# A change to a kernel

A Trainium2 kernel in raw Bass. Each change is traced through the code before it is run; then its result is given, and at the end why.

## The inputs

From the reference program:

~~~python
D_MODEL = 2048
BATCH = 1
SEQ = 256
DEPTH = 2
GRID_W = 64
CTX_LEN = 256
N_MIXERS = 2
N_ATTN = (DEPTH + N_MIXERS - 1) // N_MIXERS
N_CONV = DEPTH // N_MIXERS
DIFF_HEADS = 8
HEAD_DIM = 128
V_HEAD_DIM = 2 * HEAD_DIM
QK_WIDTH = DIFF_HEADS * 2 * HEAD_DIM
V_WIDTH = DIFF_HEADS * V_HEAD_DIM
QKV_WIDTH = 2 * QK_WIDTH + V_WIDTH
ROPE_THETA = 10000.0
Q_BLOCK = 128
CONV_W = 3
D_FF = 5632
N_MOD = 6
EPS = 1e-6
kernel_name = "hybrid_diffattn_shortconv_dit_trunk"
_drawn_inputs = setup_inputs
def setup_inputs(seed: int = 0) -> dict:
    key = jax.random.key(seed)
    ks = jax.random.split(key, 24)
    f32 = jnp.float32
    nrm = lambda k, shape, s: jax.random.normal(k, shape, f32) * s
    d = D_MODEL
    return {
        "x": nrm(ks[0], (BATCH, SEQ, d), 1.0),
        "c": nrm(ks[1], (BATCH, d), 1.0),
        "ctx": nrm(ks[2], (BATCH, CTX_LEN, d), 1.0),
        "c_ctx": nrm(ks[3], (d,), 1.0),
        "w_ada": nrm(ks[4], (DEPTH, d, N_MOD * d), 0.5 * d ** -0.5),
        "b_ada": nrm(ks[5], (DEPTH, N_MOD * d), 0.02),
        "attn_w_qkv": nrm(ks[6], (N_ATTN, d, QKV_WIDTH), d ** -0.5),
        "attn_w_o": nrm(ks[7], (N_ATTN, V_WIDTH, d), V_WIDTH ** -0.5),
        "attn_lambda_q1": nrm(ks[8], (N_ATTN, HEAD_DIM), 0.1),
        "attn_lambda_k1": nrm(ks[9], (N_ATTN, HEAD_DIM), 0.1),
        "attn_lambda_q2": nrm(ks[10], (N_ATTN, HEAD_DIM), 0.1),
        "attn_lambda_k2": nrm(ks[11], (N_ATTN, HEAD_DIM), 0.1),
        "attn_subln_gain": 1.0 + nrm(ks[12], (N_ATTN, V_HEAD_DIM), 0.02),
        "sconv_w_in": nrm(ks[13], (N_CONV, d, 3 * d), d ** -0.5),
        "sconv_conv": nrm(ks[14], (N_CONV, CONV_W, d), CONV_W ** -0.5),
        "sconv_w_out": nrm(ks[15], (N_CONV, d, d), d ** -0.5),
        "ffn_w_up": nrm(ks[16], (DEPTH, d, 2 * D_FF), d ** -0.5),
        "ffn_conv": nrm(ks[17], (DEPTH, CONV_W, 2 * D_FF), CONV_W ** -0.5),
        "ffn_w_down": nrm(ks[18], (DEPTH, D_FF, d), D_FF ** -0.5),
        "final_gain": 1.0 + nrm(ks[19], (d,), 0.02),
    }
def setup_inputs(seed=0):
    import zlib
    import numpy as np
    out = dict(_drawn_inputs(seed))
    spreads = {}
    factors = {'attn_lambda_q1': 5.025,
     'attn_lambda_k1': 6.644,
     'attn_lambda_q2': 5.146,
     'attn_lambda_k2': 4.212,
     'attn_subln_gain': 8.0,
     'final_gain': 2.919}
    for name, (base, spread) in spreads.items():
        noise = np.random.default_rng([zlib.crc32(name.encode()), seed]).standard_normal(out[name].shape)
        drawn = base * np.exp(spread * noise) if base else spread * noise
        out[name] = __import__('jax').numpy.asarray(drawn.astype(out[name].dtype))
    for name, factor in factors.items():
        out[name] = (out[name] * factor).astype(out[name].dtype)
    return out
~~~

## The kernel

This version passes the check below. Parts that the changes do not touch are left out, as marked.

~~~python
import concourse.bass as bass
from concourse import mybir
from contextlib import ExitStack
import math
F32 = mybir.dt.float32
F32R = mybir.dt.float32r
ACT = mybir.ActivationFunctionType
ALU = mybir.AluOpType
AX_X = mybir.AxisListType.X
P = 128
D = 2048
T = 256
KT = D // P
HEADS = 8
QK = 2048
D_FF = 5632
FT = D_FF // P
GRID_W = 64
HEAD_DIM = 128
# ... lines 20 to 22 left out
SLAB = 256
RING = 4
KU = 4
ADA_COLS = 512
# ... lines 27 to 31 left out
UNITS, SLABS = {}, {}
_u = _s = 0
for _name, (_slabs, _units) in PHASES.items():
    UNITS[_name], SLABS[_name] = _u, _s
# ... lines 36 to 39 left out
SCONV = 246 + 3 * 88
VECS = 246 + 3 * 88 + 3 * 16 + 3 * 88
SH1, SC1, G1, SH2, SC2, G2 = (16 * n for n in range(6))
# ... lines 43 to 46 left out
def program(nc, x, c, ctx_in, c_ctx, w_ada, b_ada, w_qkv, w_o, lq1, lk1, lq2, lk2, subln, w_in, conv_in,
            w_out, w_up, conv_ffn, w_down, final_gain, ident_in, rope_cos_in, rope_sin_in, out):
    tiles = lambda w: w.rearrange("(t p) n -> p t n", p=P)
    qkv_w, o_w, in_w, out_w = tiles(w_qkv[0]), tiles(w_o[0]), tiles(w_in[0]), tiles(w_out[0])
    up_w, dn_w = [tiles(w_up[l]) for l in range(2)], [tiles(w_down[l]) for l in range(2)]
    ada_w = [tiles(w_ada[l]) for l in range(2)]
# ... lines 53 to 55 left out
    with ExitStack() as scope:
        KB = 1024
        start = (nc.sbuf_base + 63) // 64 * 64
        at_x = start
        at_u = at_x + 32 * KB
        at_res = at_u + 96 * KB
        at_raw = at_res + 16 * KB
        at_hi = at_raw + 16 * KB
        at_lo = at_hi + 16 * KB
        at_ada = at_lo + 16 * KB
        at_small = at_ada + 10 * KB
        small = [at_small]
        def at(name, shape, dt, offset):
            return nc.alloc_sbuf_tensor_at(name, shape, dt, offset=offset)
# ... lines 70 to 77 left out
        xs = at("xs", [P, KT, 2 * T], F32R, at_x)
        res = at("res", [P, KT, T], F32, at_res)
        raw = at("raw", [P, RING, KU, SLAB], F32, at_raw)
        w_hi = at("w_hi", [P, RING, KU, SLAB], F32R, at_hi)
        w_lo = at("w_lo", [P, RING, KU, SLAB], F32R, at_lo)
        ada_ring = at("ada_ring", [P, 2, 2, ADA_COLS], F32, at_ada)
        ada_sum = at("ada_sum", [P, ADA_COLS], F32, at_ada + 8 * KB)
        ada_sum_b = at("ada_sum_b", [P, ADA_COLS], F32, at_res + 6 * KB)
        ada_ring_kv = at("ada_ring_kv", [P, 2, 2, ADA_COLS], F32, at_res + 8 * KB)
        ada_slot = lambda n: ada_ring[:, n, :, :] if n < ADA_SLOTS else ada_ring_kv[:, n - ADA_SLOTS, :, :]
        x_tok = at("x_tok", [P, 2, D], F32, at_u)
        ctx_tok = at("ctx_tok", [P, 2, D], F32, at_u + 16 * KB)
        xn_l = at("xn_l", [P, KT, T], F32, at_res)
# ... lines 91 to 97 stand in the diff
        cs = at("cs", [P, KT, 2 * T], F32R, at_u + 64 * KB)
        attn = at_u + 64 * KB
        probs = at("probs", [P, 2, 512], F32, attn)
        a_t = at("a_t", [P, 2, 512], F32, attn + 4 * KB)
        q_head = at("q_head", [P, 2, 2, T], F32, attn + 8 * KB)
        o_feat = at("o_feat", [P, 2, T], F32, attn + 12 * KB)
        o_square = at("o_square", [P, T], F32, attn + 14 * KB)
        o_rows = at("o_rows", [P, 2, 2, T], F32, attn + 16 * KB)
        heads_out = at("heads_out", [P, KT, 2 * T], F32R, at_u)
# ... lines 107 to 119 left out
        ones = little("ones", [P, P])
        vec = little("vec", [P, VECS])
        cond = little("cond", [P, 2, KT])
        ctx_mod = little("ctx_mod", [P, 32])
# ... lines 124 to 127 left out
        lam_prod = little("lam_prod", [P, 2])
        lam_exp = little("lam_exp", [P, 2])
# ... lines 130 to 138 left out
        o_rstd = little("o_rstd", [P, 2, HEADS])
        assert small[0] <= nc.sbuf_usable_end, (small[0], nc.sbuf_usable_end)
        ps = scope.enter_context(nc.psum_tensor("ps", [P, 8, 512], F32))
        sem = lambda name: scope.enter_context(nc.semaphore(name))
        vecs_loaded, ident_loaded, x_loaded, ctx_loaded = sem("vecs_loaded"), sem("ident_loaded"), sem("x_loaded"), sem("ctx_loaded")
# ... lines 144 to 155 stand in the diff
        hi_made, lo_made, w_used = sem("hi_made"), sem("lo_made"), sem("w_used")
        ada_full = [sem(f"ada_full{n}") for n in range(ADA_SLOTS_KV)]
        ada_step, ada_reduced, ada_added = sem("ada_step"), sem("ada_reduced"), sem("ada_added")
        a_copied, acc_read = sem("a_copied"), sem("acc_read")
        ctx_copied, ctx_read = sem("ctx_copied"), sem("ctx_read")
        xs_ready = sem("xs_ready")
        rot_made, rope_part, rope_done = sem("rot_made"), sem("rope_part"), sem("rope_done")
        taps_mid, taps_first, taps_done = sem("taps_mid"), sem("taps_first"), sem("taps_done")
        silu_made, gated, act_hi_made, act_made = sem("silu_made"), sem("gated"), sem("act_hi_made"), sem("act_made")
        gx_made, z_mul, z_hi_made, z_made = sem("gx_made"), sem("z_mul"), sem("z_hi_made"), sem("z_made")
        res_made, sq_made, sq_added, sq_used = sem("res_made"), sem("sq_made"), sem("sq_added"), sem("sq_used")
        var_made, inv_made, rstd_made, xm_made, xh_made, xh_hi = (
            sem("var_made"), sem("inv_made"), sem("rstd_made"), sem("xm_made"), sem("xh_made"), sem("xh_hi"))
        scores_made, max_made, neg_made, exp_done = sem("scores_made"), sem("max_made"), sem("neg_made"), sem("exp_done")
        sum_inv, lam_scaled, p1_scaled, a_made = sem("sum_inv"), sem("lam_scaled"), sem("p1_scaled"), sem("a_made")
        at_made, at_copied, o_made, o_copied, o_squared = (
            sem("at_made"), sem("at_copied"), sem("o_made"), sem("o_copied"), sem("o_squared"))
        o_var, o_inverted, o_root, o_normed, o_turned, o_gained, o_hi = (
            sem("o_var"), sem("o_inverted"), sem("o_root"), sem("o_normed"), sem("o_turned"), sem("o_gained"), sem("o_hi"))
        xt_turned, xt_kept, xt_loaded = sem("xt_turned"), sem("xt_kept"), sem("xt_loaded")
        fin_gained, fin_turned, fin_kept, fin_stored = sem("fin_gained"), sem("fin_turned"), sem("fin_kept"), sem("fin_stored")
        fin_scaled = [sem("fin_scaled0"), sem("fin_scaled1")]
        block = scope.enter_context(nc.Block())
        def wait(eng, s, n):
            if isinstance(n, int) and n <= 0:
                return
            eng.wait_ge(s, n)
        def loop(eng, n, body):
            body(0)
            if n > 1:
                with eng.Fori(1, n) as i:
                    body(i)
# ... lines 188 to 192 left out
        def o_loop(eng, body):
            body(1)
            with eng.Fori(2, 4) as i:
                body(i)
        def up_loop(eng, body):
            body(0, True)
            with eng.Fori(1, 4) as i:
                body(i, True)
            with eng.Fori(4, FT // 4) as i:
# ... lines 202 to 226 stand in the diff
                        load(s + UNITS[phase] // 4, k, w, 4 * k, 4, s * SLAB + base)
            def up(phase, w):
                with sp.Fori(0, FT // 2) as j:
                    for h in range(2):
                        for k in range(4):
                            load(2 * j + (UNITS[phase] // 4 + h), k, w, 4 * k, 4, j * SLAB + h * D_FF)
            def down(phase, w):
                with sp.Fori(0, 8) as s:
# ... lines 235 to 253 left out
            for t in range(2):
                sp.wait_ge(fin_scaled[t], 1)
                sp.dma_start(out_rows[:, t, :], out_tok[:, t, :]).then_inc(fin_stored, 16)
            sp.wait_ge(fin_stored, 32)
        @block.gpsimd
        def _(pool):
# ... lines 260 to 266 stand in the diff
                                   ada_w[layer][:, 2 * q:2 * q + 2, bass.ds(col, ADA_COLS)]
                                   ).then_inc(ada_full[q % slots], 16)
                    if isinstance(j, int) and q == 3:
                        pool.dma_start(rope_cos[:, :], rope_cos_in).then_inc(rope_loaded, 16)
                        pool.dma_start(rope_sin[:, :], rope_sin_in).then_inc(rope_loaded, 16)
            loop(pool, 16, lambda j: ada_slab(j, 0, j * ADA_COLS + ADA_FIRST * ADA_COLS, ADA_SLOTS_KV))
            pool.wait_ge(w_used, UNITS["o"])
            pool.dma_start(x_again[:, :, :], x_rows).then_inc(xt_loaded, 16)
            with pool.Fori(16, 40) as j:
                ada_slab(j, 1, j * ADA_COLS + (-16 * ADA_COLS))
        @block.scalar
        def _(se):
# ... lines 279 to 288 left out
            for dst, src in loads:
                se.dma_start(dst, src).then_inc(vecs_loaded, 16)
            assert len(loads) == 19
            se.dma_start(x_tok[:, :, :], x_rows).then_inc(x_loaded, 16)
            se.dma_start(ctx_tok[:, :, :], ctx_rows).then_inc(ctx_loaded, 16)
            se.wait_ge(vecs_made, 1)
            nc.scalar.activation(cond[:, :, :], vec[:, COND:COND + 32].rearrange("p (c k) -> p c k", c=2), ACT.Silu).then_inc(cond_made, 1)
            se.wait_ge(lam_summed, 1)
            nc.scalar.activation(lam_exp[:, :], ps[:, 6, 0:2], ACT.Exp).then_inc(lam_exped, 1)
            for n, (loaded, tok) in enumerate(((x_loaded, x_tok), (ctx_loaded, ctx_tok))):
                se.wait_ge(loaded, 16)
                for t in range(2):
                    wait(se, rows_squared, 2 * n + t)
                    nc.scalar.activation(squares[:, :], tok[:, t, :], ACT.Square,
# ... lines 303 to 331 stand in the diff
                else:
                    se.wait_ge(w_used, per_slab * s + (UNITS[phase] + per_slab))
                nc.scalar.activation(dst, ps[:, bank:bank + 2, 0:T], ACT.Copy).then_inc(a_copied, 1)
            def rotate(n):
                se.wait_ge(acc_read, n + 1)
                for d in range(4):
                    last = nc.scalar.activation(rot[32 * d:32 * d + 32, :, :], y_qk[32 * (d ^ 1):32 * (d ^ 1) + 32, :, :], ACT.Copy)
                last.then_inc(rot_made, 1)
            def k_point(k, s, h):
                if k == 2:
                    se.wait_ge(w_used, 4 * s + (UNITS["k"] + 4))
                    nc.scalar.activation(k_t[:, bass.ds(2 * s, 2), T:2 * T], ps[:, 2:4, 0:T], ACT.Copy).then_inc(ctx_copied, 1)
                    wait(se, rope_done, s)
# ... lines 345 to 354 left out
            def res_point(k, phase, s, h, n_res, per_slab=4):
                if k == 2:
                    wait(se, res_made, s + n_res)
                    copy_a(phase, s, 2 * h, y[:, :, :], per_slab)
                if k == 3:
                    se.wait_ge(res_made, s + (n_res + 1))
                    wait(se, sq_added, s + n_res)
# ... lines 362 to 364 left out
            def gained(s):
                wait(se, fin_turned, s)
                for m in range(2):
                    last = nc.scalar.activation(part_a[:, m, :], res[:, bass.ds(2 * s + m, 1), :], ACT.Copy,
                                                scale=vec[:, bass.ds(2 * s + (FGAIN + m), 1)])
# ... lines 370 to 374 left out
            def norm_tail(n_norm, table):
                se.wait_ge(inv_made, n_norm + 1)
                nc.scalar.activation(part_c[:, 1, :], part_c[:, 0, :], ACT.Sqrt).then_inc(rstd_made, 1)
                def two(i):
                    for b, part in ((0, part_a), (1, part_b)):
                        n = 2 * i + b
                        se.wait_ge(xm_made, n + (8 * n_norm + 1))
                        for m in range(2):
                            last = nc.scalar.activation(part[:, m, :], part[:, m, :], ACT.Identity,
                                                        scale=vec[:, bass.ds(2 * n + (table + 16 + m), 1)],
                                                        bias=vec[:, bass.ds(2 * n + (table + m), 1)])
                        last.then_inc(xh_made, 1)
                        se.wait_ge(xh_made, n + (8 * n_norm + 1))
                        nc.scalar.activation(xs[:, bass.ds(2 * n, 2), 0:T], part[:, :, :], ACT.Copy).then_inc(xh_hi, 1)
                with se.Fori(0, 4) as i:
                    two(i)
            def up_copy(phase, j, which, h):
                wait(se, taps_done, 2 * j + (TAPS[phase] + which))
                copy_a(phase, 2 * j + which, 2 * h, y[:, :, :])
            def up_mid(phase, j, which, part):
                se.wait_ge(acc_read, 2 * j + (SLABS[phase] + which + 1))
                for m in range(2):
                    last = nc.scalar.activation(part[:, m, :], y[:, m, :], ACT.Copy,
                                                scale=vec[:, bass.ds(2 * j + tap_column(phase, which, m, 1), 1)])
# ... lines 399 to 402 left out
            def up_hi(phase, j):
                se.wait_ge(gated, j + (PAIRS[phase] + 1))
                nc.scalar.activation(act[:, bass.ds(2 * j, 2), 0:T], part_a[:, :, :], ACT.Copy).then_inc(act_hi_made, 1)
            def g_point(k, phase, j, h):
                if k == 2:
                    up_copy(phase, j, 0, h)
                if k == 3:
                    wait(se, act_made, j + PAIRS[phase])
# ... lines 411 to 414 left out
                if k == 2:
                    up_copy(phase, j, 1, h)
                if k == 3:
                    up_mid(phase, j, 1, part_b)
            first = lambda i, h: isinstance(i, int) and i == 0 and h == 0
# ... lines 420 to 426 stand in the diff
            def v_pair(i):
                for h in range(2):
                    for k in range(4):
                        hi(2 * i + (UNITS["v"] // 4 + h), k)
                        if first(i, h):
# ... lines 432 to 434 left out
            loop(se, 4, v_pair)
            def exponentials(h, t):
                n = 2 * h + t
                se.wait_ge(neg_made, n + 1)
                wait(se, at_made, n)
# ... lines 440 to 442 left out
            def keep_a(h, t):
                n = 2 * h + t
                se.wait_ge(at_made, n + 1)
                wait(se, o_made, n - 1)
                nc.scalar.activation(a_t[:, t, :], ps[:, 6, :], ACT.Copy).then_inc(at_copied, 1)
            def square_o(h, parity):
                for t in range(2):
                    n = 2 * h + t
                    se.wait_ge(o_copied, n + 1)
                    wait(se, o_squared, n)
# ... lines 453 to 457 left out
            def gain(h):
                se.wait_ge(o_turned, h + 1)
                se.wait_ge(xs_ready, h + 8)
# ... lines 461 to 464 left out
                nc.scalar.activation(heads_out[:, bass.ds(2 * h, 2), 0:T], o_feat[:, :, :], ACT.Copy).then_inc(o_hi, 1)
# ... lines 466 to 561 left out
            def sin_point(k, j, h, which):
# ... lines 563 to 566 left out
                elif which == 1:
# ... lines 568 to 570 left out
                    if k == 3:
                        se.wait_ge(gx_made, j + 1)
                        wait(se, z_mul, j)
                        for m in range(2):
                            last = nc.scalar.activation(part_b[:, m, :], y[:, m, :], ACT.Copy,
                                                        scale=vec[:, bass.ds(2 * j + (SCONV + 16 + m), 1)])
# ... lines 577 to 620 left out
            nc.scalar.activation(out_tok[:, 1, :], out_tok[:, 1, :], ACT.Copy, scale=row_rstd[:, 1:2]).then_inc(fin_scaled[1], 1)
        @block.vector
        def _(ve):
# ... lines 624 to 630 left out
            last.then_inc(vecs_made, 1)
            ve.wait_ge(vecs_made, 1)
# ... lines 633 to 638 left out
            nc.vector.tensor_tensor(lam_prod[:, :], lam4[:, 0, :], lam4[:, 1, :], ALU.mult).then_inc(lam_multiplied, 1)
            nc.vector.tensor_scalar(gain_o[:, :], vec[:, SUBLN:SUBLN + 2], 1.0 - LAM_INIT, None, ALU.mult)
            ve.wait_ge(plus_one, 1)
            nc.vector.tensor_copy(ctx_mod[:, :], vec[:, 0:32]).then_inc(plus_one, 1)
            ve.wait_ge(lam_exped, 1)
            nc.vector.tensor_tensor(neg_lam[:, :], lam_exp[:, 1:2], lam_exp[:, 0:1], ALU.subtract).then_inc(lam_part, 1)
            ve.wait_ge(lam_part, 1)
            nc.vector.tensor_scalar(neg_lam[:, :], neg_lam[:, :], LAM_INIT, None, ALU.subtract).then_inc(lam_made, 1)
            ve.wait_ge(rows_squared, 4)
            nc.vector.tensor_scalar(row_var[:, :], row_sum[:, :], 1.0 / D, EPS, ALU.mult, ALU.add).then_inc(rows_var, 1)
            ve.wait_ge(rows_var, 1)
            nc.vector.reciprocal(row_inv[:, :], row_var[:, :]).then_inc(rows_inv, 1)
            ve.wait_ge(rows_rstd, 1)
            for n, tok in enumerate((x_tok, ctx_tok)):
# ... lines 653 to 684 stand in the diff
                    ve.wait_ge(ada_full[slot], 32 * j + 16 * (q // ADA_SLOTS_KV + 1))
                else:
                    slot = q % ADA_SLOTS
                    ve.wait_ge(ada_full[slot], 64 * j + 16 * (q // ADA_SLOTS + 1 - 32))
                for b in range(2):
                    t = 2 * q + b
                    w, scalar = ada_slot(slot)[:, b, :], cond[:, 0, t:t + 1]
                    if t == 0:
                        wait(ve, ada_reduced, j + (1 - buffers))
                        nc.vector.tensor_scalar(sums[:, :], w, scalar, None, ALU.mult).then_inc(ada_step, 1)
                    else:
                        ve.wait_ge(ada_step, 16 * j + t)
                        nc.vector.scalar_tensor_tensor(out=sums[:, :], in0=w, scalar=scalar, in1=sums[:, :],
                                                       op0=ALU.mult, op1=ALU.add).then_inc(ada_step, 1)
            def ada_add(j):
                ve.wait_ge(ada_reduced, j + 1)
                v = vec[:, bass.ds(4 * j + 4 * ADA_FIRST, 4)]
                nc.vector.tensor_tensor(v, v, ps[:, 6, 0:4], ALU.add).then_inc(ada_added, 1)
# ... lines 703 to 721 left out
            def add_b(n, bank, dst):
                ve.wait_ge(a_copied, n + 1)
                nc.vector.tensor_tensor(dst, dst, ps[:, bank:bank + 2, T:2 * T], ALU.add).then_inc(acc_read, 1)
# ... lines 725 to 767 left out
            def norm_tail(n_norm):
# ... lines 769 to 783 left out
                with ve.Fori(0, 3) as i:
                    for b in range(2):
                        low(2 * i + b, b)
                        ve.wait_ge(xs_ready, 2 * i + (8 * n_norm + 16 + b + 1))
# ... lines 788 to 814 left out
            def gate_pair(phase, j):
# ... lines 816 to 818 left out
                nc.vector.tensor_tensor(part_a[:, :, :], part_a[:, :, :], part_b[:, :, :], ALU.mult).then_inc(gated, 1)
            def low_pair(phase, j):
                ve.wait_ge(act_hi_made, j + (PAIRS[phase] + 1))
                nc.vector.tensor_tensor(act[:, bass.ds(2 * j, 2), T:2 * T], part_a[:, :, :], act[:, bass.ds(2 * j, 2), 0:T],
                                        ALU.subtract).then_inc(act_made, 1)
            first = lambda i, h: isinstance(i, int) and i == 0 and h == 0
# ... lines 825 to 831 stand in the diff
            loop(ve, 4, k_pair)
            def v_pair(i):
                for h in range(2):
                    for k in range(4):
                        lo(2 * i + (UNITS["v"] // 4 + h), k)
                        if first(i, h):
# ... lines 838 to 842 left out
            def row_max(h, t):
# ... lines 844 to 847 left out
                nc.vector.tensor_scalar(s_neg[:, :], s_max[:, :], -SCALE, None, ALU.mult).then_inc(neg_made, 1)
            def combine(h, t):
# ... lines 850 to 853 left out
                nc.vector.tensor_scalar(s_lam[:, :], s_inv[:, 1:2], neg_lam[:, 0:1], None, ALU.mult).then_inc(lam_scaled, 1)
                ve.wait_ge(lam_scaled, n + 1)
                nc.vector.tensor_scalar(probs[:, 1, :], probs[:, 1, :], s_lam[:, 0:1], None, ALU.mult).then_inc(p1_scaled, 1)
                ve.wait_ge(p1_scaled, n + 1)
                nc.vector.scalar_tensor_tensor(out=probs[:, 0, :], in0=probs[:, 0, :], scalar=s_inv[:, 0:1],
                                               in1=probs[:, 1, :], op0=ALU.mult, op1=ALU.add).then_inc(a_made, 1)
            def keep_o(h, t, parity):
                ve.wait_ge(o_made, 2 * h + (t + 1))
                if t == 0:
                    wait(ve, o_turned, h - 1)
                nc.vector.tensor_copy(o_rows[:, parity, t, :], ps[:, 7, 0:T]).then_inc(o_copied, 1)
            def invert(h):
                ve.wait_ge(o_squared, 2 * h + 2)
                v = o_sum[:, :, bass.ds(h, 1)]
                nc.vector.tensor_scalar(v, v, 1.0 / T, EPS, ALU.mult, ALU.add).then_inc(o_var, 1)
# ... lines 869 to 1052 left out
            nc.vector.tensor_scalar(out_tok[:, 0, :], out_tok[:, 0, :], row_rstd[:, 0:1], None, ALU.mult).then_inc(fin_scaled[0], 1)
        @block.tensor
        def _(pe):
            mm = nc.tensor.matmul
            pe.wait_ge(ident_loaded, 16)
            pe.wait_ge(vecs_loaded, 16 * 19)
            for tile, n in enumerate((128, 118, 104, 104, 104, 88, 88, 88)):
                last = nc.tensor.transpose(ps[:, tile // 4, 128 * (tile % 4):128 * (tile % 4) + n], vec_rows[0:n, tile, :], ident[0:n, 0:n])
            last.then_inc(vecs_turned, 1)
            pe.wait_ge(ones_made, 1)
# ... lines 1063 to 1102 stand in the diff
                    for m in range(2):
                        cols = slice(P * m, P * m + P)
                        mm(ps[:, bank + m, :], w_hi[:, slot, t, cols], src[:, tile + t, :],
                           start=(is_first and t == 0), stop=False)
                        last = mm(ps[:, bank + m, 0:T], w_lo[:, slot, t, cols], src[:, tile + t, 0:T],
                                  start=False, stop=(is_last and t == n_tiles - 1))
                last.then_inc(w_used, 1)
            def ada_reduce(j, sums=ada_sum):
                pe.wait_ge(ada_step, 16 * j + 16)
                wait(pe, ada_added, j)
# ... lines 1113 to 1115 left out
            def ada_in_pair(phase, i, h, k):
                if h == 0 and k == 0 and not (isinstance(i, int) and phase == "k"):
# ... lines 1118 to 1120 left out
            def sum_squares(n_norm):
                pe.wait_ge(sq_added, 8 * (n_norm + 1))
                for m in range(2):
                    last = mm(ps[:, 7, 0:T], ones[:, :], part_b[:, m, :], start=(m == 0), stop=(m == 1))
                last.then_inc(sq_used, 1)
# ... lines 1126 to 1145 stand in the diff
                for h in range(2):
                    if first(i, h):
                        pe.wait_ge(acc_read, SLABS["v"] - 1)
                        pe.wait_ge(ctx_read, SLABS["v"])
                    for k in range(4):
                        pe.wait_ge(lo_made, 8 * i + (UNITS["v"] + 4 * h + k + 1))
                        for src, bank in ((xs, 4 * h), (cs, 2)):
                            if src is cs and k == 0 and not first(i, h):
# ... lines 1154 to 1161 left out
                        last.then_inc(w_used, 1)
                        ada_in_pair("v", i, h, k)
            loop(pe, 4, v_pair)
            def scores(h, t, parity):
# ... lines 1166 to 1168 left out
                wait(pe, exp_done, 2 * n)
# ... lines 1170 to 1172 left out
            def turn_a(h, t):
                n = 2 * h + t
                pe.wait_ge(a_made, n + 1)
                wait(pe, at_copied, n)
# ... lines 1177 to 1179 left out
            def weigh(h, t):
                n = 2 * h + t
                pe.wait_ge(at_copied, n + 1)
                wait(pe, o_copied, n)
# ... lines 1184 to 1361 left out
def _rope_tables(np):
    half = HEAD_DIM // 2
    inv = (1.0 / (np.float32(10000.0) ** (np.arange(0, half, 2, dtype=np.float32) / np.float32(half)))).astype(np.float32)
    row = np.repeat(np.arange(T // GRID_W, dtype=np.float32), GRID_W)
    col = np.tile(np.arange(GRID_W, dtype=np.float32), T // GRID_W)
# ... lines 1367 to 1390 left out
~~~

## The check

Each version is built for the chip and then run in the instruction-level simulator with its race detector on. The run must end, and the outputs must be finite and agree with the reference within bounds. A version can fail by a data race, a semaphore race, a deadlock, NaN or inf, wrong values, a read of memory that it has not written, or a refusal by the build. The simulator fills memory that was never written with NaN and refuses most reads of bytes that still belong to an earlier tile.

## Change 1, to the kernel above

~~~diff
--- before.py
+++ after.py
@@ -91,7 +91,9 @@
         xn_c = at("xn_c", [P, KT, T], F32, at_u + 32 * KB)
         start_ring = at("start_ring", [P, 4, 2, ADA_COLS], F32, at_u + 48 * KB)
         vec_rows = at("vec_rows", [P, 8, P], F32, at_hi)
-        mod_rows = at("mod_rows", [2, 2, ADA_COLS], F32, at_hi + 4 * KB)
+        mod_rows = at("mod_rows", [2, 2, ADA_COLS], F32, at_ada + 4 * KB)
+        sums_ring = at("sums_ring", [P, 4, 2, ADA_COLS], F32, at_u)
+        start_sum = at("start_sum", [P, 2, ADA_COLS], F32, at_ada)
         squares = at("squares", [P, D], F32, at_lo)
         k_t = at("k_t", [P, 2 * HEADS, 2 * T], F32, at_u)
         v_rows = at("v_rows", [P, 4, D], F32, at_u + 32 * KB)
@@ -144,12 +146,14 @@
         rope_loaded = sem("rope_loaded")
         start_full = [sem(f"start_full{n}") for n in range(4)]
         start_used = sem("start_used")
+        sums_full = [sem(f"sums_full{n}") for n in range(4)]
+        start_step, start_reduced = sem("start_step"), sem("start_reduced")
         ones_made, vecs_turned, vecs_made, plus_one = sem("ones_made"), sem("vecs_turned"), sem("vecs_made"), sem("plus_one")
         cond_made, lam_multiplied, lam_summed, lam_exped, lam_part, lam_made = (
             sem("cond_made"), sem("lam_multiplied"), sem("lam_summed"), sem("lam_exped"), sem("lam_part"), sem("lam_made"))
         rows_squared, rows_var, rows_inv, rows_rstd, rows_normed = (
             sem("rows_squared"), sem("rows_var"), sem("rows_inv"), sem("rows_rstd"), sem("rows_normed"))
-        xn_turned, xn_kept = sem("xn_turned"), sem("xn_kept")
+        xn_turned, xn_kept, ctx_kept = sem("xn_turned"), sem("xn_kept"), sem("ctx_kept")
         mod_copied, mod_turned, mod_made, h_made, h_hi = (
             sem("mod_copied"), sem("mod_turned"), sem("mod_made"), sem("h_made"), sem("h_hi"))
         raw_full = [sem(f"raw_full{n}") for n in range(RING)]
@@ -202,25 +206,33 @@
                 body(i, False)
         @block.sync
         def _(sp):
-            def first_modulation(g, back=0):
-                for half, first in ((0, SC1 * P), (1, SH1 * P)):
-                    for q in range(8):
-                        n = 16 * g + (8 * half + q - 16 * back)
-                        wait(sp, start_used, n - 3)
-                        sp.dma_start(start_ring[:, q % 4, :, :],
-                                     ada_w[0][:, 2 * q:2 * q + 2, bass.ds(g * ADA_COLS + (first - back * ADA_COLS), ADA_COLS)]
-                                     ).then_inc(start_full[q % 4], 16)
-            first_modulation(0)
-            with sp.Fori(2, 5) as g:
-                first_modulation(g, 1)
+            def ada_rows(q, col):
+                return ada_w[0][:, 2 * q:2 * q + 2, col:col + ADA_COLS]
+            def to_multiply(n, q, col):
+                wait(sp, start_used, n - 3)
+                sp.dma_start(start_ring[:, q % 4, :, :], ada_rows(q, col)).then_inc(start_full[q % 4], 16)
+            def to_sum(n, q, col):
+                wait(sp, start_step, 4 * (n - 3))
+                sp.dma_start(sums_ring[:, q % 4, :, :], ada_rows(q, col)).then_inc(sums_full[q % 4], 16)
             def load(quad, slot, w, tile, n_tiles, col):
                 wait(sp, lo_made, 4 * quad + slot - 3)
                 sp.dma_start(raw[:, slot, 0:n_tiles, :], w[:, tile:tile + n_tiles, bass.ds(col, SLAB)]
                              ).then_inc(raw_full[slot], 16)
-            def k_slab(s):
+            def k_unit(s, k):
+                load(s + UNITS["k"] // 4, k, qkv_w, 4 * k, 4, s * SLAB + QK)
+            for b, col in enumerate((SC1, SH1)):
+                for q in range(8):
+                    to_multiply(8 * b + q, q, col * P)
+            sp.wait_ge(xn_turned, 8)
+            for g in range(1, 4):
+                for q in range(8):
+                    to_sum(8 * (g - 1) + q, q, SC1 * P + g * ADA_COLS)
+                    to_multiply(8 * (g + 1) + q, q, SH1 * P + g * ADA_COLS)
+                k_unit(0, g - 1)
+            k_unit(0, 3)
+            with sp.Fori(1, 8) as s:
                 for k in range(4):
-                    load(s + UNITS["k"] // 4, k, qkv_w, 4 * k, 4, s * SLAB + QK)
-            loop(sp, 8, k_slab)
+                    k_unit(s, k)
             def plain(phase, w, base):
                 with sp.Fori(0, 8) as s:
                     for k in range(4):
@@ -260,7 +272,7 @@
             nc.gpsimd.memset(ones[:, :], 1.0).then_inc(ones_made, 1)
             def ada_slab(j, layer, col, slots=ADA_SLOTS):
                 for q in range(8):
-                    if isinstance(j, int) and q == 2:
+                    if isinstance(j, int) and q == 0:
                         pool.wait_ge(xs_ready, 8)
                     wait(pool, ada_step, 16 * j + (2 * q + 2 - 2 * slots))
                     pool.dma_start(ada_slot(q % slots),
@@ -303,29 +315,38 @@
                                          accum_out=row_sum[:, 2 * n + t:2 * n + t + 1]).then_inc(rows_squared, 1)
             se.wait_ge(rows_inv, 1)
             nc.scalar.activation(row_rstd[:, :], row_inv[:, :], ACT.Sqrt).then_inc(rows_rstd, 1)
-            def first_modulation(g):
-                for b in range(2):
-                    n = 2 * g + b
-                    wait(se, start_used, 8 * n + 8)
-                    wait(se, mod_turned, n - 1)
-                    nc.scalar.activation(mod_rows[:, b, :], ps[0:2, 2 + b, :], ACT.Copy).then_inc(mod_copied, 1)
+            def copy_rows(b, n, n_used):
+                se.wait_ge(start_used, n_used)
+                wait(se, mod_turned, n)
+                nc.scalar.activation(mod_rows[:, b, :], ps[0:2, 6 + b, :], ACT.Copy).then_inc(mod_copied, 1)
+            def modulate(g):
                 se.wait_ge(mod_made, 2 * g + 2)
-                if isinstance(g, int):
-                    se.wait_ge(xn_kept, 16)
                 for m, (xn, dst) in enumerate(((xn_l, xs), (xn_c, cs))):
                     table = ctx_mod if m else vec
-                    for k in range(4):
-                        last = nc.scalar.activation(
-                            xn[:, bass.ds(4 * g + k, 1), :], xn[:, bass.ds(4 * g + k, 1), :], ACT.Identity,
-                            scale=table[:, bass.ds(4 * g + (SC1 + k), 1)], bias=table[:, bass.ds(4 * g + (SH1 + k), 1)])
+                    for k in range(4 * g, 4 * g + 4):
+                        last = nc.scalar.activation(xn[:, k, :], xn[:, k, :], ACT.Identity,
+                                                    scale=table[:, SC1 + k:SC1 + k + 1], bias=table[:, SH1 + k:SH1 + k + 1])
                     last.then_inc(h_made, 1)
                     se.wait_ge(h_made, 2 * g + (m + 1))
-                    nc.scalar.activation(dst[:, bass.ds(4 * g, 4), 0:T], xn[:, bass.ds(4 * g, 4), :], ACT.Copy).then_inc(h_hi, 1)
-            loop(se, 4, first_modulation)
+                    nc.scalar.activation(dst[:, 4 * g:4 * g + 4, 0:T], xn[:, 4 * g:4 * g + 4, :], ACT.Copy).then_inc(h_hi, 1)
             def hi(quad, slot, n_tiles=KU):
                 se.wait_ge(raw_full[slot], 16 * quad + 16)
                 wait(se, w_used, 4 * quad + slot - 3)
                 nc.scalar.activation(w_hi[:, slot, 0:n_tiles, :], raw[:, slot, 0:n_tiles, :], ACT.Copy).then_inc(hi_made, 1)
+            copy_rows(0, 0, 8)
+            copy_rows(1, 0, 16)
+            for i in range(8):
+                se.wait_ge(xn_turned, 8 + i + 1)
+                nc.scalar.activation(xn_c[:, 2 * i:2 * i + 2, :], ps[:, i % 2, :].rearrange("p (k t) -> p k t", k=2), ACT.Copy
+                                     ).then_inc(ctx_kept, 1)
+            se.wait_ge(xn_kept, 8)
+            se.wait_ge(ctx_kept, 8)
+            modulate(0)
+            for g in range(1, 4):
+                copy_rows(1, g + 1, 8 * g + 16)
+                hi(0, g - 1)
+                modulate(g)
+            hi(0, 3)
             def copy_a(phase, s, bank, dst, per_slab=4):
                 if phase == "o" and isinstance(s, int) and s == 0:
                     se.wait_ge(w_used, UNITS["o"] + O_FIRST.index((0, 3)) + 1)
@@ -420,7 +441,10 @@
             def k_pair(i):
                 for h in range(2):
                     for k in range(4):
-                        hi(2 * i + h, k)
+                        if not isinstance(i, int):
+                            hi(2 * i + h, k)
+                        elif h == 0:
+                            hi(1, k)
                         if not first(i, h):
                             k_point(k, 2 * i + (h - 1), 1 - h)
             loop(se, 4, k_pair)
@@ -653,32 +677,53 @@
                 for t in range(2):
                     nc.vector.tensor_scalar(tok[:, t, :], tok[:, t, :], row_rstd[:, 2 * n + t:2 * n + t + 1], None, ALU.mult
                                             ).then_inc(rows_normed, 1)
-            for n, xn in enumerate((xn_l, xn_c)):
-                def keep(i):
-                    for b in range(2):
-                        ve.wait_ge(xn_turned, 2 * i + (8 * n + b + 1))
-                        nc.vector.tensor_copy(xn[:, bass.ds(4 * i + 2 * b, 2), :],
-                                              ps[:, b, :].rearrange("p (k t) -> p k t", k=2)).then_inc(xn_kept, 1)
-                loop(ve, 4, keep)
+            for i in range(8):
+                ve.wait_ge(xn_turned, i + 1)
+                nc.vector.tensor_copy(xn_l[:, 2 * i:2 * i + 2, :], ps[:, i % 2, :].rearrange("p (k t) -> p k t", k=2)).then_inc(xn_kept, 1)
             ve.wait_ge(plus_one, 2)
-            def first_modulation(g):
-                for b in range(2):
-                    col = (SC1, SH1)[b]
-                    ve.wait_ge(mod_turned, 2 * g + (b + 1))
-                    both = ps[:, 4 + b, 0:8].rearrange("p (k c) -> p c k", c=2)
-                    for m, table in enumerate((vec, ctx_mod)):
-                        v = table[:, bass.ds(4 * g + col, 4)]
-                        last = nc.vector.tensor_tensor(v, v, both[:, m, :], ALU.add)
-                    last.then_inc(mod_made, 1)
+            def add_mod(col, products):
+                for m, table in enumerate((vec, ctx_mod)):
+                    v = table[:, col:col + 4]
+                    last = nc.vector.tensor_tensor(v, v, products[:, m, :], ALU.add)
+                last.then_inc(mod_made, 1)
+            def low_h(g):
                 for m, (xn, dst) in enumerate(((xn_l, xs), (xn_c, cs))):
                     ve.wait_ge(h_hi, 2 * g + (m + 1))
-                    nc.vector.tensor_tensor(dst[:, bass.ds(4 * g, 4), T:2 * T], xn[:, bass.ds(4 * g, 4), :],
-                                            dst[:, bass.ds(4 * g, 4), 0:T], ALU.subtract).then_inc(xs_ready, 1)
-            loop(ve, 4, first_modulation)
+                    nc.vector.tensor_tensor(dst[:, 4 * g:4 * g + 4, T:2 * T], xn[:, 4 * g:4 * g + 4, :],
+                                            dst[:, 4 * g:4 * g + 4, 0:T], ALU.subtract).then_inc(xs_ready, 1)
+            def start_chunk(g, q):
+                ve.wait_ge(sums_full[q % 4], 16 * (2 * (g - 1) + q // 4 + 1))
+                for t in (2 * q, 2 * q + 1):
+                    for m in range(2):
+                        w, scalar = sums_ring[:, q % 4, t % 2, :], cond[:, m, t:t + 1]
+                        if t == 0:
+                            wait(ve, start_reduced, g - 1)
+                            nc.vector.tensor_scalar(start_sum[:, m, :], w, scalar, None, ALU.mult).then_inc(start_step, 1)
+                        else:
+                            ve.wait_ge(start_step, 32 * (g - 1) + 2 * t + m - 1)
+                            nc.vector.scalar_tensor_tensor(out=start_sum[:, m, :], in0=w, scalar=scalar, in1=start_sum[:, m, :],
+                                                           op0=ALU.mult, op1=ALU.add).then_inc(start_step, 1)
             def lo(quad, slot, n_tiles=KU):
                 ve.wait_ge(hi_made, 4 * quad + (slot + 1))
                 nc.vector.tensor_tensor(w_lo[:, slot, 0:n_tiles, :], raw[:, slot, 0:n_tiles, :],
                                         w_hi[:, slot, 0:n_tiles, :], ALU.subtract).then_inc(lo_made, 1)
+            turned = lambda b: ps[:, 4 + b, 0:8].rearrange("p (k c) -> p c k", c=2)
+            for b, col in enumerate((SC1, SH1)):
+                ve.wait_ge(mod_turned, b + 1)
+                add_mod(col, turned(b))
+            for g in range(1, 4):
+                for q in range(4):
+                    start_chunk(g, q)
+                low_h(g - 1)
+                lo(0, g - 1)
+                for q in range(4, 8):
+                    start_chunk(g, q)
+                ve.wait_ge(start_reduced, g)
+                add_mod(SC1 + 4 * g, ps[:, 4, 0:8].rearrange("p (c k) -> p c k", c=2))
+                ve.wait_ge(mod_turned, g + 2)
+                add_mod(SH1 + 4 * g, turned(1))
+            low_h(3)
+            lo(0, 3)
             def ada_chunk(j, q, sums=ada_sum, buffers=1):
                 if buffers == 2:
                     slot = q % ADA_SLOTS_KV
@@ -825,7 +870,10 @@
             def k_pair(i):
                 for h in range(2):
                     for k in range(4):
-                        lo(2 * i + h, k)
+                        if not isinstance(i, int):
+                            lo(2 * i + h, k)
+                        elif h == 0:
+                            lo(1, k)
                         if not first(i, h):
                             k_point(k, 2 * i + (h - 1), 1 - h)
                         ada_in_pair("k", i, h, k)
@@ -1063,40 +1111,67 @@
             pe.wait_ge(lam_multiplied, 1)
             mm(ps[:, 6, 0:2], ones[:, :], lam_prod[:, :], start=True, stop=True).then_inc(lam_summed, 1)
             pe.wait_ge(cond_made, 1)
-            def mod_products(g, b):
-                wait(pe, mod_copied, 2 * g + (b - 1))
+            def mod_products(b, n):
+                wait(pe, mod_copied, n // 8 - 1)
                 for q in range(8):
-                    pe.wait_ge(start_full[q % 4], 64 * g + 16 * (2 * b + q // 4 + 1))
+                    pe.wait_ge(start_full[q % 4], 16 * (n // 4 + q // 4 + 1))
                     for t in range(2):
-                        last = mm(ps[0:2, 2 + b, :], cond[:, :, 2 * q + t], start_ring[:, q % 4, t, :],
+                        last = mm(ps[0:2, 6 + b, :], cond[:, :, 2 * q + t], start_ring[:, q % 4, t, :],
                                   start=(q == 0 and t == 0), stop=(q == 7 and t == 1))
                     last.then_inc(start_used, 1)
-            def mod_turn(n, b):
+            def mod_turn(b, n):
                 pe.wait_ge(mod_copied, n + 1)
-                wait(pe, mod_made, n - 1)
+                wait(pe, mod_made, 2 * n - 2)
                 for t in range(4):
                     last = nc.tensor.transpose(ps[:, 4 + b, 2 * t:2 * t + 2], mod_rows[:, b, P * t:P * t + P], ident[0:2, 0:2])
                 last.then_inc(mod_turned, 1)
-            def first_modulation(g):
-                mod_products(g, 0)
-                if g > 0:
-                    mod_turn(2 * g - 1, 1)
-                mod_products(g, 1)
-                mod_turn(2 * g, 0)
-            first_modulation(0)
-            pe.wait_ge(vecs_made, 1)
-            for n, tok in enumerate((x_tok, ctx_tok)):
+            def turn_tokens(n, tok):
                 pe.wait_ge(rows_normed, 2 * n + 2)
                 for i in range(8):
-                    wait(pe, xn_kept, 8 * n + i - 1)
+                    if n == 0:
+                        wait(pe, xn_kept, i - 1)
+                    elif i < 2:
+                        pe.wait_ge(xn_kept, 7 + i)
+                    else:
+                        pe.wait_ge(ctx_kept, i - 1)
                     for k in range(2):
                         for t in range(2):
                             last = nc.tensor.transpose(ps[:, i % 2, T * k + P * t:T * k + P * t + P],
                                                        tok[:, t, P * (2 * i + k):P * (2 * i + k) + P], ident[:, :])
                     last.then_inc(xn_turned, 1)
+            mod_products(0, 0)
+            pe.wait_ge(vecs_made, 1)
+            turn_tokens(0, x_tok)
+            mod_turn(0, 0)
+            mod_products(1, 8)
+            mod_turn(1, 1)
+            turn_tokens(1, ctx_tok)
+            def k_unit(i, h, k):
+                if h == 0 and isinstance(i, int):
+                    pe.wait_ge(xs_ready, 2 * k + 1)
+                pe.wait_ge(lo_made, 8 * i + (4 * h + k + 1))
+                for src, bank in ((xs, 4 * h), (cs, 2)):
+                    if src is cs and h == 0 and isinstance(i, int):
+                        pe.wait_ge(xs_ready, 2 * k + 2)
+                    if src is cs and k == 0:
+                        wait(pe, ctx_read, 2 * i + h)
+                    for t in range(4):
+                        for m in range(2):
+                            cols = slice(P * m, P * m + P)
+                            mm(ps[:, bank + m, :], w_hi[:, k, t, cols], src[:, 4 * k + t, :], start=(k == 0 and t == 0), stop=False)
+                            last = mm(ps[:, bank + m, 0:T], w_lo[:, k, t, cols], src[:, 4 * k + t, 0:T], start=False, stop=(k == 3 and t == 3))
+                last.then_inc(w_used, 1)
             for g in range(1, 4):
-                first_modulation(g)
-            mod_turn(7, 1)
+                mod_products(1, 8 * (g + 1))
+                pe.wait_ge(start_step, 32 * g)
+                pe.wait_ge(mod_made, 2 * g)
+                for m in range(2):
+                    for t in range(4):
+                        last = mm(ps[:, 4, 4 * m + t:4 * m + t + 1], start_sum[:, m, P * t:P * t + P], ones[:, 0:1], start=True, stop=True)
+                last.then_inc(start_reduced, 1)
+                mod_turn(1, g + 1)
+                k_unit(0, 0, g - 1)
+            k_unit(0, 0, 3)
             def unit(quad, slot, bank, src, tile, n_tiles, is_first, is_last):
                 pe.wait_ge(lo_made, 4 * quad + (slot + 1))
                 for t in range(n_tiles):
@@ -1126,20 +1201,13 @@
             first = lambda i, h: isinstance(i, int) and i == 0 and h == 0
             def k_pair(i):
                 for h in range(2):
+                    if first(i, h):
+                        continue
+                    if isinstance(i, int):
+                        pe.wait_ge(mod_made, 8)
                     wait(pe, acc_read, 2 * i + (h - 1))
                     for k in range(4):
-                        if first(i, h):
-                            pe.wait_ge(xs_ready, 2 * (k + 1))
-                        pe.wait_ge(lo_made, 8 * i + (4 * h + k + 1))
-                        for src, bank in ((xs, 4 * h), (cs, 2)):
-                            if src is cs and k == 0:
-                                wait(pe, ctx_read, 2 * i + h)
-                            for t in range(4):
-                                for m in range(2):
-                                    cols = slice(P * m, P * m + P)
-                                    mm(ps[:, bank + m, :], w_hi[:, k, t, cols], src[:, 4 * k + t, :], start=(k == 0 and t == 0), stop=False)
-                                    last = mm(ps[:, bank + m, 0:T], w_lo[:, k, t, cols], src[:, 4 * k + t, 0:T], start=False, stop=(k == 3 and t == 3))
-                        last.then_inc(w_used, 1)
+                        k_unit(i, h, k)
                         ada_in_pair("k", i, h, k)
             loop(pe, 4, k_pair)
             def v_pair(i):
~~~

### Trace

1. The diff, hunk by hunk.
   - Buffers: `mod_rows` moves from `at_hi + 4 KB` to `at_ada + 4 KB`. New `sums_ring` at `at_u` (4·2·512·4 = 16 KiB) and `start_sum` at `at_ada` (4 KiB).
   - Semaphores: `sums_full[0..3]`, `start_step`, `start_reduced`, `ctx_kept` are added.
   - Sync queue: group 0 still goes through `start_ring`. Groups 1 to 3 send scale columns to `sums_ring` and shift columns to `start_ring`, interleaved with the first k slab.
   - Pool: the `xs_ready >= 8` wait moves from q == 2 to q == 0.
   - Scalar: `copy_rows` reads `ps[0:2, 6 + b, :]` instead of banks 2 and 3. It keeps `xn_c`, and `hi(0, 0..3)` is issued early.
   - Vector: `xn_l` only, then `start_chunk`, `low_h`, `lo(0, ..)`.
   - Tensor: `mod_products` writes banks 6 and 7. The token turns are reordered, and a reduction into bank 4 and an early `k_unit(0, 0, ..)` are added.
   - `k_pair` on three engines skips slab 0.

2. SBUF overlays. `sums_ring` covers at_u 0..16 KiB, which is `x_tok`. Its last readers are the eight turns of `turn_tokens(0, x_tok)`, and the sync queue has `sp.wait_ge(xn_turned, 8)` before the first `to_sum`; closed. `k_t` later covers the same bytes. Its first writer shown waits `w_used` 4, which follows `k_unit(0,0,3)`, which follows `lo(0, 3)`, which follows every `start_chunk` on the vector queue; closed.

3. `start_sum` and `mod_rows` occupy 0..4 and 4..8 KiB of `at_ada`, which are `ada_ring` slots 0 and 1. Pool's first write to slot 0 is at j = 0, q = 0, now behind `xs_ready` 8. That count comes from `low_h(3)`, which needs `modulate(3)` and `mod_made` 8, hence the last reduction and the last turn; closed. `w_hi` slot 1 no longer meets `mod_rows`, which is why that moved. `vec_rows` under `w_hi` slot 0 was read before `vecs_turned`. `squares` under `w_lo` was finished before the vector's `rows_squared >= 4` wait.

4. Ring counts. `to_sum(n)` waits `start_step` 4(n-3): n = 4 waits 4, the four steps of chunk 0; n = 23 waits 80, the steps of chunks 0 to 19. The vector waits `sums_full[q % 4]` at 16·(2(g-1) + q//4 + 1): g = 1, q = 0 gives 16; g = 3, q = 7 gives 96, and each slot receives 6 loads. `mod_products(1, 32)` waits 16·(8 + q//4 + 1), ending at 160; 40 loads over 4 slots give 10 each. Agreed.

5. Step counts. In `start_chunk`, t = 1, m = 0 waits 1 and m = 1 waits 2, the previous step of the same half. t = 0 of g = 2 waits `start_reduced` 1. The tensor engine waits `start_step` 32g. Agreed.

6. Can the g loop stall? For g = 1 the tensor engine does `mod_products(1, 16)`, with scalar needing `start_used` 24 and then doing `hi(0, 0)`. The vector's `lo(0, 0)` needs that `hi`, and `modulate(0)` needs only `mod_made` 2 and the kept tokens. Then `start_step` 32, `start_reduced` 1 and `mod_turn(1, 2)` follow, and `k_unit(0,0,0)` needs `lo_made` 1 and `xs_ready` 2. No cycle.

7. Banks 0 to 5. The early k slab writes 0, 1, 2, 3. Banks 0 and 1 were last read for `xn_c`; `xs_ready` 1 follows `ctx_kept` 8 on scalar. Bank 4: the reduction waits `mod_made` 2g, after the vector's previous read. Slab 1 writes 4 and 5 behind `mod_made` 8; closed. The eight one-column products are each `start=True, stop=True`. By the Trainium skill's PSUM page, `first_mm` clears bits and not data, so earlier columns stay.

8. Banks 6 and 7. Does anyone else use bank 6 at this point? The tensor queue has `mm(ps[:, 6, 0:2], ones[:, :], lam_prod[:, :], ...).then_inc(lam_summed, 1)`, then `pe.wait_ge(cond_made, 1)`, then `mod_products(0, 0)`. The reader of the lambda sums is on scalar: `nc.scalar.activation(lam_exp[:, :], ps[:, 6, 0:2], ACT.Exp).then_inc(lam_exped, 1)`.

9. What holds `mod_products(0, 0)` behind that read? Its waits: `wait(pe, mod_copied, 0 // 8 - 1)` is -1, which emits nothing. `start_full[0] >= 16` is a load the sync queue issues first, with `wait(sp, start_used, -3)` emitting nothing. `cond_made >= 1` is raised by the Silu, which stands in front of `se.wait_ge(lam_summed, 1)` and the Exp. Completion of the Silu says nothing about the Exp.

10. Could an earlier tensor wait cover it? `ident_loaded`, `vecs_loaded`, `ones_made` and `lam_multiplied` all precede the lambda product itself, and the Exp waits for that product. `lam_exped` is waited on by the vector shown, with no tensor wait between the product and `mod_products`. These stretches are printed without a gap on both queues.

11. Overlap: the first product writes `ps[0:2, 6, 0:512]` with `start=True`; the Exp reads partitions 0 to 127, columns 0:2. Bytes in partitions 0 and 1 coincide. The same bank and first quadrant are touched by two engines, which the skill's PSUM page gives as a collision needing a semaphore even without shared bytes. With the old banks 2 and 3 the pair did not meet.

12. Is the window real? After the Silu, scalar must still run the Exp. The skill's ScalarE page says a switch to another table set costs about 2.7 µs, and tensor may start as soon as `cond_made` rises. If `ada_rows(0, ..)` has landed by then, the write comes before or during the read. In any case no semaphore orders the two.

13. Remaining use of banks 6 and 7: `copy_rows(0, 0, 8)` waits `start_used` 8. The `mod_products(1, 16)` overwrite of bank 7 waits `mod_copied` 1 only, but `mod_turn(1, 1)` earlier on the same queue waited `mod_copied` 2; for g = 2, `mod_turn(1, 2)` waited 3. Closed. `ada_reduce` on bank 6 comes after `ada_step`, which follows pool's `xs_ready` 8.

14. Weighing: the overlays, ring counts and queue order hold. The one fault is the move of the scale products into bank 6, whose lambda sums scalar has still to read, with only `cond_made` between. A corrupted lambda is a possible later consequence, but the unordered write and read come first, near the start of the run. The forecast is a data race on PSUM bank 6.

Verdict before the run: it fails with a data race (chance of passing: 4 in 100).

### Result

The version failed with a data race.

~~~text
PsumBankConflict: PSUM bank conflict (core 0): Activation READ(ps) and the earlier PE WRITE(ps) both use PSUM bank 6, partitions 0-31, and nothing orders them: the earlier instruction is PE instruction #17 and engine Activation is only synchronized with PE instructions through #9.
Prior Instruction I-9914 :  PE Matmult out=[dt.float32@ps_set+3072:[[4096, 2], [1, 512]]] in=[dt.float32@start_ring_62_set+3584:[[4096, 128], [1, 512]], dt.float32@cond_93_set+7:[[32, 128], [16, 2]]] start_tensor_calc=False stop_tensor_calc=False tile_size=(128, 32) tile_position=(0, 0)  update:S[start_used]++1
Current Instruction I-1153 : ACT Activation wait:S[lam_summed]>=1 out=[dt.float32@lam_exp_100_set:[[2, 128], [1, 2]]] in=[dt.float32@ps_set+3072:[[4096, 128], [1, 2]], 0, 1, 0] func=ActivationFunctionType.Exp  update:S[lam_exped]++1
~~~

## Trying a fix

Steps 8 to 12 found this fault. The message's Activation is the Exp that waits `lam_summed` 1 and reads `ps` bank 6; its PE write, instruction #17, is a `mod_products(0, 0)` matmul, while Activation is synchronized with PE only through #9. The tensor queue needs a wait on `lam_exped`.

~~~diff
--- before.py
+++ after.py
@@ -1112,4 +1112,5 @@
             mm(ps[:, 6, 0:2], ones[:, :], lam_prod[:, :], start=True, stop=True).then_inc(lam_summed, 1)
             pe.wait_ge(cond_made, 1)
+            pe.wait_ge(lam_exped, 1)
             def mod_products(b, n):
                 wait(pe, mod_copied, n // 8 - 1)
~~~

The Exp raises `lam_exped` on completion, so every product in bank 6 now follows its read. The Exp needs only `lam_summed`, raised earlier on the tensor queue, and the scalar work in front of it, so no cycle forms. The vector's wait on the same count is unaffected. Bank 7 has no such early reader. The main risk is a second fault in the reordered start or in left-out lines; the ring counts and overlays recount correctly. Chance of passing: 88 in 100.

The patched version passed the check.

The run confirms that the wait on `lam_exped` closes the race and that no other fault stops the check; the patched version was not run on a chip. The patch cures the fault and leaves the change whole. It gives up the overlap of the first scale products with the Exp. Another place to mend is the bank of the lambda sums: bank 2, for instance, has its next printed writer in `k_unit(0, 0, 0)`, behind `xs_ready`, which the vector raises only after its own wait on `lam_exped`.

## Why change 1 failed

The deciding rule is that two engines which touch one PSUM bank and quadrant need a semaphore between them; it is the PSUM page's, and the message applies it. In the kernel before the change, the products used banks 2 and 3, so nothing but the lambda product wrote bank 6 near the Exp.

A chip could be harmed if the loads land before the Exp has read (not run): the products can overwrite the sums in partitions 0 and 1, and the PSUM page gives a real collision error with wrong reads.

The trace in hindsight. Step 9 decided it, and it holds: `cond_made` orders tensor behind the Silu, not behind the Exp. Step 12 left open whether the loads would land in time; in the simulator the message puts the eighth scale product ahead of the Exp, so they did there. Its table-switch delay is a guess for this pair, since that Silu and Exp lie in different sets is not established by anything printed. Steps 2 and 13 lean partly on left-out lines (the value of `UNITS["k"]`, the body of `ada_reduce`). The patched version keeps the overlays and ring counts of steps 2 to 7, and its passing run supports their closures in the simulator.

To carry over. When a change moves matmul outputs to another PSUM bank, list every earlier value in that bank and find the wait that puts the new writer behind its last reader; a semaphore raised by an instruction in front of that reader on the same engine does not do it.
